# A change to a kernel

A Trainium2 kernel in Tile. Each change is traced through the code before it is run; then its result is given, and at the end why.

## The inputs

From the reference program:

~~~python
D_MODEL = 1024
BATCH = 1
SEQ = 1024
DEPTH = 2
RET_HEADS = 4
RET_DK = 64
RET_DV = 128
RET_CHUNK = 128
RET_THETA = 10000.0
DSA_HEADS = 8
DSA_KV_HEADS = 2
DSA_DH = 64
DSA_ROT = DSA_DH // 4
ROPE_THETA = 500000.0
IDX_HEADS = 4
IDX_DH = 64
IDX_ROT = IDX_DH // 4
TOPK_MAX = 256
Q_BLOCK = 128
GLA_HEADS = 4
GLA_DK = 64
GLA_DV = 128
GLA_RANK = 16
GLA_TAU = 16.0
GLA_CHUNK = 64
N_BRANCH = 3
RMS_EPS = 1e-6
RET_W = RET_HEADS * RET_DV
DSA_W = DSA_HEADS * DSA_DH
GLA_W = GLA_HEADS * GLA_DV
IN_WIDTH = sum(w for _, w in IN_SPLITS)
kernel_name = "hybrid_retention_dsa_gla_gated_merge"
_drawn_inputs = setup_inputs
def setup_inputs(seed: int = 0) -> dict:
    key = jax.random.key(seed)
    ks = jax.random.split(key, 16)
    D = D_MODEL
    nrm = jax.random.normal
    x = nrm(ks[0], (BATCH, SEQ, D), jnp.float32)
    c = nrm(ks[1], (BATCH, D), jnp.float32)
    positions = (jnp.arange(SEQ, dtype=jnp.int32)[None, :]
                 + jax.random.randint(ks[2], (BATCH, 1), 0, 4096, dtype=jnp.int32))
    ada_w = nrm(ks[3], (DEPTH, D, 3 * D), jnp.float32) * (0.1 * D ** -0.5)
    ada_b = nrm(ks[4], (DEPTH, 3 * D), jnp.float32) * 0.02
    pre_norm = 1.0 + 0.05 * nrm(ks[5], (DEPTH, D), jnp.float32)
    post_norm = 1.0 + 0.05 * nrm(ks[6], (DEPTH, D), jnp.float32)
    w_in = nrm(ks[7], (DEPTH, D, IN_WIDTH), jnp.float32) * (D ** -0.5)
    gla_w_lr = nrm(ks[8], (DEPTH, GLA_RANK, GLA_HEADS * GLA_DK), jnp.float32) * (GLA_RANK ** -0.5)
    gla_b_lr = 0.1 * nrm(ks[9], (DEPTH, GLA_HEADS * GLA_DK), jnp.float32)
    w_br_ret = nrm(ks[10], (DEPTH, RET_W, D), jnp.float32) * (RET_W ** -0.5)
    w_br_dsa = nrm(ks[11], (DEPTH, DSA_W, D), jnp.float32) * (DSA_W ** -0.5)
    w_br_gla = nrm(ks[12], (DEPTH, GLA_W, D), jnp.float32) * (GLA_W ** -0.5)
    w_out = nrm(ks[13], (DEPTH, D, D), jnp.float32) * (D ** -0.5)
    return {"x": x, "c": c, "positions": positions, "ada_w": ada_w, "ada_b": ada_b,
            "pre_norm": pre_norm, "post_norm": post_norm, "w_in": w_in,
            "gla_w_lr": gla_w_lr, "gla_b_lr": gla_b_lr, "w_br_ret": w_br_ret,
            "w_br_dsa": w_br_dsa, "w_br_gla": w_br_gla, "w_out": w_out}
def setup_inputs(seed=0):
    import zlib
    import numpy as np
    out = dict(_drawn_inputs(seed))
    spreads = {}
    factors = {'pre_norm': 5.45,
     'post_norm': 8.0,
     'gla_w_lr': 7.748,
     'gla_b_lr': 49.143,
     'w_br_dsa': 5.296}
    for name, (base, spread) in spreads.items():
        noise = np.random.default_rng([zlib.crc32(name.encode()), seed]).standard_normal(out[name].shape)
        drawn = base * np.exp(spread * noise) if base else spread * noise
        out[name] = __import__('jax').numpy.asarray(drawn.astype(out[name].dtype))
    for name, factor in factors.items():
        out[name] = (out[name] * factor).astype(out[name].dtype)
    return out
~~~

## The kernel

This version passes the check below. Parts that the changes do not touch are left out, as marked.

~~~python
import math
from contextlib import ExitStack
import concourse.bass as bass
import concourse.tile as tile
from concourse import mybir
from concourse._compat import with_exitstack
FT = mybir.dt.float32
FR = mybir.dt.float32r
BF = mybir.dt.bfloat16
U8 = mybir.dt.uint8
I32 = mybir.dt.int32
AF = mybir.ActivationFunctionType
OP = mybir.AluOpType
S = 1024
TOPK = 256
D = 1024
NB = 8
DEPTH = 2
# ... lines 19 to 21 left out
C_DQ, C_DK, C_DG = 1536, 2048, 2304
C_IQ, C_GQ, C_GK, C_GV, C_GG, C_GA, C_MG = 2816, 3140, 3396, 3652, 4164, 4676, 4692
# ... lines 24 to 59 left out
def tile_trunk(ctx: ExitStack, tc: tile.TileContext, x, c, positions, ada_w, ada_b, pre_norm, post_norm,
               w_in, gla_w_lr, gla_b_lr, w_br_ret, w_br_dsa, w_br_gla, w_out, kconst, kmask, out, dbg=None,
               depth=DEPTH):
    nc = tc.nc
    V, A, G, T, SY = nc.vector, nc.scalar, nc.gpsimd, nc.tensor, nc.sync
    PS = bass.MemoryType.PSUM
    def tap(name, ap):
        if dbg and name in dbg:
            SY.dma_start(dbg[name], ap)
    consts = ctx.enter_context(tc.tile_pool(name="consts", bufs=1))
    hpool = ctx.enter_context(tc.tile_pool(name="hpool", bufs=1))
    ring = ctx.enter_context(tc.tile_pool(name="ring", bufs=4))
    small = ctx.enter_context(tc.tile_pool(name="small", bufs=1))
    dram = ctx.enter_context(tc.tile_pool(name="dram", bufs=1, space=bass.MemoryType.DRAM))
    psum = ctx.enter_context(tc.tile_pool(name="psum", bufs=1, space=PS))
# ... lines 75 to 81 stand in the diff
        return psum.tile([128, 512], FT, tag="sc", bufs=2, name="sc")
    kc = consts.tile([128, K_END], FT, name="kc")
    SY.dma_start(kc, kconst)
    km = consts.tile([128, 512], U8, name="km")
    ident = kc[:, K_ID:K_ID + 128]
    negh = consts.tile([128, 32], FT, name="negh")
# ... lines 88 to 93 left out
    cau_inv = consts.tile([128, 128], FT, name="cau_inv")
    V.tensor_scalar(cau_inv, kc[:, K_CAU:K_CAU + 128], INVIS, None, op0=OP.mult)
    sn = consts.tile([128, NB, 40], FT, name="sn")
    nsn = consts.tile([128, NB, 40], FT, name="nsn")
    cs = consts.tile([128, NB, 40], FT, name="cs")
    hTh = hpool.tile([128, 8, S], FR, name="hTh")
# ... lines 100 to 110 stand in the diff
    V.tensor_copy(km, kmf)
    pi = p0.tile([128, NB], I32, name="pi")
    SY.dma_start(pi, positions.rearrange("o (b p) -> p (o b)", p=128), allow_slow_non_contiguous=True)
    pf = p0.tile([128, NB], FT, name="pf")
    V.tensor_copy(pf, pi)
    ang = p0.tile([128, NB, 40], FT, name="ang")
    V.tensor_tensor(out=ang, in0=pf[:, :, None].to_broadcast([128, NB, 40]),
                    in1=kc[:, None, K_FR:K_FR + 40].to_broadcast([128, NB, 40]), op=OP.mult)
    kk = p0.tile([128, NB, 40], FT, name="kk")
    V.tensor_scalar(kk, ang, 1.0 / TWO_PI, None, op0=OP.mult)
    V.tensor_scalar(kk, kk, MAGIC, None, op0=OP.add)
    V.tensor_scalar(kk, kk, MAGIC, None, op0=OP.subtract)
# ... lines 123 to 125 left out
    A.activation(sn, ang, AF.Sin)
    A.activation(ang, ang, AF.Abs)
    A.activation(cs, ang, AF.Sin, bias=halfpi, scale=-1.0)
    V.tensor_scalar(nsn, sn, -1.0, None, op0=OP.mult)
    tap("sn", sn)
# ... lines 131 to 175 stand in the diff
        return got
    def mm3(ps, ah, al, bh, bl, start, stop):
        T.matmul(ps, ah, bh, start=start, stop=False)
        T.matmul(ps, ah, bl, start=False, stop=False)
        T.matmul(ps, al, bh, start=False, stop=stop)
# ... lines 181 to 197 stand in the diff
    def make_h(pl, b, xt, rA, rS):
        ht = pl.tile([128, D], FT, tag="hht", bufs=1, name="hht")
        ss = pl.tile([128, 1], FT, tag="hss", bufs=2, name="hss")
        A.activation(ht, xt, AF.Square, accum_out=ss)
        rr = pl.tile([128, 1], FT, tag="hrr", bufs=2, name="hrr")
        rsq(rr, ss, 1, 1.0 / D, EPS)
        V.scalar_tensor_tensor(ht, xt, rr, rA, op0=OP.mult, op1=OP.mult)
        G.tensor_add(ht, ht, rS)
        tap(f"h{b}", ht)
        for hf in range(2):
            ps = tpp()
            for k in range(4):
                T.transpose(ps[:, blk(k)], ht[:, blk(hf * 4 + k)], ident)
            ks = slice(hf * 4, hf * 4 + 4)
            pv = ps.rearrange("p (k n) -> p k n", k=4)
            A.copy(hTh[:, ks, blk(b)], pv)
            V.tensor_sub(hTl[:, ks, blk(b)], pv, hTh[:, ks, blk(b)].bitcast(FT))
    def load_row(pl, l, i, tag):
        t = pl.tile([128, D], FT, tag=tag, bufs=1, name=tag)
        SY.dma_start(t, row_of(rows[l, i, :]))
        return t
    def rope16(pl, X, nh, b):
        t = pl.tile([128, 8, 2, 8], FT, tag="rt16", bufs=2, name="rt16")[:, :nh]
        def tb(tab):
            return tab[:, b, None, 32:40].to_broadcast([128, nh, 8])
        G.tensor_mul(t[:, :, 0, :], X[:, :, 8:16], tb(nsn))
        G.tensor_mul(t[:, :, 1, :], X[:, :, 0:8], tb(sn))
# ... lines 225 to 239 stand in the diff
            T.transpose(ps[:, blk(s)], wn[:, blk(s)], ident)
# ... lines 241 to 299 stand in the diff
            ps3 = tpp()
            for a in range(2):
# ... lines 302 to 322 stand in the diff
                n = min(512, N - c0)
                for h in range(4):
# ... lines 325 to 331 stand in the diff
                        V.scalar_tensor_tensor(w[:, c0:c0 + n], r[:, :n], wh, w[:, c0:c0 + n],
                                               op0=OP.mult, op1=OP.add)
# ... lines 334 to 359 stand in the diff
                V.tensor_tensor(out=rb[:, :, 1, :], in0=pv[:, :, 0, :],
                                in1=sn[:, p, None, 0:32].to_broadcast([128, 4, 32]), op=OP.mult)
                G.tensor_add(ra, ra, rb)
                rf = ra.rearrange("p h a d -> p (h a d)")
                ps2 = tpp()
                T.transpose(ps2[:, 0:128], rf[:, 0:128], ident)
                T.transpose(ps2[:, 128:256], rf[:, 128:256], ident)
                A.copy(qT[:, blk(p)], ps2[:, 0:128])
                A.copy(kT[:, blk(p)], ps2[:, 128:256])
                for s in range(2):
                    V.tensor_scalar(kd[:, p, s * 64:(s + 1) * 64], rf[:, 128 + s * 64:192 + s * 64],
                                    kc[:, K_TE + 2 * g + s:K_TE + 2 * g + s + 1], None, op0=OP.mult)
            wv = wload(wl, [(C_RV + g * 256, 256)])
# ... lines 373 to 378 stand in the diff
                for s in range(2):
                    T.matmul(sp[s][:, 0:128], kT[s * 64:(s + 1) * 64, blk(p)], qT[s * 64:(s + 1) * 64, blk(p)],
                             start=True, stop=True)
                at = pr.tile([128, 256], FT, tag="at", bufs=2, name="at")
# ... lines 383 to 392 stand in the diff
                        T.matmul(op[s][:, 0:128], qd[s * 64:(s + 1) * 64, :], st[s * 64:(s + 1) * 64, :],
                                 start=False, stop=True)
                if p < NB - 1:
                    kv = scp()
                    for s in range(2):
                        T.matmul(kv[s * 64:(s + 1) * 64, 0:128], kd[:, p, s * 64:(s + 1) * 64], vo[:, p, blk(s)],
                                 start=True, stop=True)
                    sn_ = pr.tile([128, 128], FT, tag="st", bufs=2, name="st")
                    if p == 0:
                        V.tensor_copy(sn_, kv[:, 0:128])
                    else:
# ... lines 404 to 448 stand in the diff
                T.matmul(ps, wlr[:, blk(g)], aT[:, hs], start=True, stop=True)
                V.tensor_scalar(mn[:, hs], ps, blr[:, g:g + 1], 0.0, op0=OP.add, op1=OP.min)
                A.activation(ab[:, hs], ps, AF.Abs, bias=blr[:, g:g + 1])
            A.activation(ab, ab, AF.Exp, scale=-1.0)
            A.activation(ab, ab, AF.Ln, bias=1.0)
            V.tensor_sub(mn, mn, ab)
# ... lines 455 to 476 stand in the diff
                qs = slice(o0, o0 + 256)
                bq = bc[:, qs]
                X = pg.tile([128, 6, 256], FT, tag="X", bufs=1, name="X")
                for n, h in enumerate(LEVELS):
                    e = pg.tile([128, 256], FT, tag="e", bufs=2, name="e")
# ... lines 482 to 493 left out
                kd = pg.tile([128, 256], FT, tag="kd", bufs=2, name="kd")
# ... lines 495 to 499 left out
                for p2 in range(2):
                    p = qq * 2 + p2
                    pb = slice(p2 * 128, (p2 + 1) * 128)
# ... lines 503 to 524 left out
                    for s in range(2):
# ... lines 526 to 530 left out
                                     Xb.rearrange("p (n a h) -> p n a h", a=2, h=h)[:, :, 1, :], start=True, stop=True)
                        T.matmul(sp[:, 384:512], kT[rs, p * 128:(p + 1) * 128], qT[rs, p * 128:(p + 1) * 128],
                                 start=True, stop=True)
                        for n, h in enumerate(LEVELS):
                            hh = lambda ap: ap.rearrange("p (n h) -> p n h", h=h)
# ... lines 536 to 542 stand in the diff
                        for c in range(2):
                            if sts[c] is None:
# ... lines 545 to 565 stand in the diff
        kth = pd.tile([128, 2, S], FR, name="kth")
        ktl = pd.tile([128, 2, S], FR, name="ktl")
        v2 = pd.tile([128, NB, 2, 2, 64], FR, name="v2")
        den = pd.tile([128, NB, 8], FT, name="den")
        pe = pool(f"pe{l}")
        wk = wload(wl, [(C_DK, 256)])
        for p in range(NB):
# ... lines 573 to 576 left out
            pv = ps[:, 128:256].rearrange("p (h d) -> p h d", h=2)
            A.copy(v2[:, p, :, 0, :], pv)
            V.tensor_sub(v2[:, p, :, 1, :], pv, v2[:, p, :, 0, :].bitcast(FT))
            hl = pe.tile([128, 2, 2, 2, 64], FT, tag="khl", bufs=2, name="khl")
# ... lines 581 to 588 left out
            A.copy(ktl[:, :, blk(p)], ps2[:, 256:512].rearrange("p (n k) -> p n k", n=2))
        for cq in range(2):
            wq = wload(wl, [(C_DQ + cq * 256, 256)])
            for p in range(NB):
                ps = nat(wq, p, 256)
# ... lines 594 to 609 stand in the diff
            for _ in range(TOPK // 8):
                V.max(m8, w)
                V.match_replace(w, m8, w, TAKEN)
            V.tensor_scalar(w, w, TAKEN, NEG, op0=OP.not_equal, op1=OP.mult)
        def attend(i):
            N = (i + 1) * 128
            qn = qo[:, i, :].rearrange("p (h d) -> p h d", d=64)
            hl = pb.tile([128, 8, 2, 64], FT, tag="qhl", bufs=1, name="qhl")
            A.copy(hl[:, :, 0, :].bitcast(FR), qn)
            G.tensor_sub(hl[:, :, 1, :], qn, hl[:, :, 0, :])
            qs_ = pb.tile([128, 8, 128], FR, tag="qs", bufs=1, name="qs")
            for n in range(2):
                ps = tpp()
                for g in range(4):
# ... lines 624 to 630 stand in the diff
                    mx = pb.tile([128, 4], FT, tag="mx", bufs=4, name="mx")
                    nch = (N + 511) // 512
                    for c in range(nch):
                        w = min(512, N - c * 512)
                        ks = slice(c * 512, c * 512 + w)
# ... lines 636 to 659 left out
                A.copy(ot, O)
                on = tpp()
                for g in range(4):
                    T.matmul(on[:, g * 64:(g + 1) * 64], ot[:, blk(g)], kc[:, K_SEL:K_SEL + 64], start=True, stop=True)
                rd = pb.tile([128, 4], FT, tag="rd", bufs=2, name="rd")
# ... lines 665 to 690 stand in the diff
        yh, yl = [], []
        for k in range(8):
# ... lines 693 to 714 stand in the diff
        pw = pool(f"pw{l}")
        last = l == depth - 1
        rG = load_row(pw, l, 2, "rG")
        if not last:
            rA, rS = load_row(pw, l + 1, 1, "rA"), load_row(pw, l + 1, 0, "rS")
        for hf in range(2):
            if hf:
                yh, yl = [], []
                for k in range(8):
                    a = py.tile([128, 512], FR, tag="yh", bufs=8, name="yh")
                    b = py.tile([128, 512], FR, tag="yl", bufs=8, name="yl")
# ... lines 726 to 728 left out
                    yl.append(b)
            y2 = pw.tile([128, 4, D], FT, tag="y2", bufs=1, name="y2")
            ss = pw.tile([128, 4, 4], FT, tag="yss", bufs=2, name="yss")
            for ct_ in range(4):
                w = wload(w_out[l], [(ct_ * 256, 256)])
# ... lines 734 to 741 stand in the diff
                    sq = pw.tile([128, 256], BF, tag="ysq", bufs=1, name="ysq")
                    A.activation(sq, ps[:, :256], AF.Square, accum_out=ss[:, p, ct_:ct_ + 1])
                    if ct_ == 3:
                        b = hf * 4 + p
# ... lines 746 to 748 left out
                        xt = pw.tile([128, D], FT, tag="xt", bufs=2, name="xt")
# ... lines 750 to 761 left out
def kernel(**inputs):
# ... lines 763 to 769 left out
    for name, a in data:
        arrays[f"in_{name}"] = a
        args.append(nc.dram_tensor(f"in_{name}", a.shape, mybir.dt.from_np(a.dtype), kind="ExternalInput").ap())
    args.append(nc.dram_tensor("out_0", (1, S, D), FT, kind="ExternalOutput").ap())
# ... lines 774 to 777 left out
~~~

## The check

Each version is built for the chip and then run in the instruction-level simulator with its race detector on. The run must end, and the outputs must be finite and agree with the reference within bounds. A version can fail by a data race, a semaphore race, a deadlock, NaN or inf, wrong values, a read of memory that it has not written, or a refusal by the build. The simulator fills memory that was never written with NaN and refuses most reads of bytes that still belong to an earlier tile. Tile gives a tile its slot at its first write; tiles of one tag take their slots in the order in which the code first writes them, while other ready work may be reordered; a deadlock over slots is found when the kernel is built. The race detector takes semaphore waits and drains, with what follows from them, as order. Queue order serves between TensorE's matmuls and transposes, except in the row-tile case below; on another engine it does not order a compute instruction's write after an earlier compute instruction's read, whatever the distance. It also counts as data races, when nothing orders them, two engines on one PSUM bank and 32-partition quadrant, reads included; two matmuls from different row tiles of one tiling mode into one bank and quadrant; and two Pool instructions in which different Q7 cores both read or both write the same 16 partitions, the cores being counted from each operand's start partition. A wait on an engine's compute instruction covers its earlier compute instructions. Most reads of SBUF or PSUM bytes last written under another tensor's name are refused, padding included.

## Change 1, to the kernel above

~~~diff
--- before.py
+++ after.py
@@ -75,7 +75,9 @@
     def pool(name, bufs=1, side=None):
         return tc.alloc_tile_pool(name=name, bufs=bufs, side=side, reuse_waits="tile")
     def acc():
-        return psum.tile([128, 512], FT, tag="acc", bufs=4, name="acc")
+        return psum.tile([128, 512], FT, tag="acc", bufs=3, name="acc")
+    def otp():
+        return psum.tile([128, 512], FT, tag="o", bufs=1, name="o")
     def tpp():
         return psum.tile([128, 512], FT, tag="tp", bufs=2, name="tp")
     def scp():
@@ -100,11 +102,15 @@
     hTl = hpool.tile([128, 8, S], FR, name="hTl")
     yscr = dram.tile([2, 8, 128, S], FT, name="yscr")
     xscr = dram.tile([NB, 128, D], FT, name="xscr")
+    mscr = dram.tile([8, 128, S], FT, name="mscr")
     gscr = dram.tile([NB, 128, 512], FT, name="gscr")
     rows = dram.tile([DEPTH, 3, D], FT, name="rows")
     def rsq(dst, ssq, n, mul, eps):
         G.tensor_scalar(dst, ssq, mul, eps, op0=OP.mult, op1=OP.add)
         G.tensor_tensor(out=dst, in0=dst, in1=negh[:, :n], op=OP.pow)
+    ones = consts.tile([128, 128], FT, name="ones")
+    V.memset(ones, 1.0)
+    th = consts.tile([128, 8], FT, name="th")
     p0 = pool("p0")
     kmf = p0.tile([128, 512], FT, name="kmf")
     SY.dma_start(kmf, kmask)
@@ -131,45 +137,49 @@
     tap("cs", cs)
     ct = p0.tile([128, 8], FT, name="ct")
     SY.dma_start(ct, c.rearrange("o (k p) -> p (o k)", p=128), allow_slow_non_contiguous=True)
-    th = p0.tile([128, 8], FT, name="th")
     A.activation(th, ct, AF.Tanh, scale=0.5)
     V.scalar_tensor_tensor(th, th, 1.0, ct, op0=OP.add, op1=OP.mult)
     V.tensor_scalar(th, th, 0.5, None, op0=OP.mult)
     def row_of(ap):
         return bass.AP(tensor=ap.tensor, offset=ap.offset, ap=[[0, 128], [1, D]])
-    for l in range(depth):
-        for part in (1, 0, 2):
-            ps = (acc(), acc())
-            for k in range(8):
-                aw = p0.tile([128, D], FT, name="aw", bufs=6)
-                SY.dma_start(aw, ada_w[l, k * 128:(k + 1) * 128, part * D:(part + 1) * D])
-                for hf in range(2):
-                    T.matmul(ps[hf], th[:, k:k + 1].to_broadcast([128, 128]), aw[:, hf * 512:(hf + 1) * 512],
-                             start=k == 0, stop=k == 7)
-            br = p0.tile([128, D], FT, name="br", bufs=2)
-            SY.dma_start(br, row_of(ada_b[l, part * D:(part + 1) * D]))
-            gn = p0.tile([128, D], FT, name="gn", bufs=2)
-            if part:
-                SY.dma_start(gn, row_of((pre_norm if part == 1 else post_norm)[l]))
-            for hf in range(2):
-                s = slice(hf * 512, (hf + 1) * 512)
-                V.scalar_tensor_tensor(br[:, s], ps[hf], 1.0 if part == 1 else 0.0, br[:, s], op0=OP.add, op1=OP.add)
-            if part:
-                V.tensor_mul(br, br, gn)
-            SY.dma_start(rows[l, part:part + 1, :], br[0:1, :])
-    p0.release()
-    def wload(src, segs, nk=8, pl=None, width=256):
-        pl = pl or ring
+    rA = p0.tile([128, D], FT, name="rA")
+    rS = p0.tile([128, D], FT, name="rS")
+    bA = p0.tile([128, D], FT, name="bA")
+    bS = p0.tile([128, D], FT, name="bS")
+    gA = p0.tile([128, D], FT, name="gA")
+    aS = p0.tile([128, D], FT, name="aS")
+    pA = (acc(), acc())
+    for k in range(8):
+        aw = p0.tile([128, 2 * D], FT, name="aw", bufs=3)
+        SY.dma_start(aw, ada_w[0, k * 128:(k + 1) * 128, 0:2 * D])
+        for hf in range(2):
+            T.matmul(pA[hf], th[:, k:k + 1].to_broadcast([128, 128]), aw[:, D + hf * 512:D + (hf + 1) * 512],
+                     start=k == 0, stop=k == 7)
+        if k:
+            V.scalar_tensor_tensor(aS, aw[:, 0:D], th[:, k:k + 1], aS, op0=OP.mult, op1=OP.add)
+        else:
+            V.tensor_scalar(aS, aw[:, 0:D], th[:, 0:1], None, op0=OP.mult)
+    SY.dma_start(bA, row_of(ada_b[0, D:2 * D]))
+    SY.dma_start(gA, row_of(pre_norm[0]))
+    SY.dma_start(bS, row_of(ada_b[0, 0:D]))
+    for hf in range(2):
+        s = slice(hf * 512, (hf + 1) * 512)
+        V.scalar_tensor_tensor(rA[:, s], pA[hf], 1.0, bA[:, s], op0=OP.add, op1=OP.add)
+        pS = tpp()
+        T.matmul(pS, ones, aS[:, s], start=True, stop=True)
+        V.tensor_add(rS[:, s], pS, bS[:, s])
+    V.tensor_mul(rA, rA, gA)
+    def wload(src, segs, nk=8, width=256):
         got = []
-        for q in range(nk // 4):
-            raw = pl.tile([128, 4, width], FT, tag="raw", bufs=3, name="raw")
+        for q in range(nk // 2):
+            raw = ring.tile([128, 2, width], FT, tag="raw", bufs=3, name="raw")
             off = 0
             for c0, n in segs:
                 SY.dma_start(raw[:, :, off:off + n],
-                             src[q * 512:(q + 1) * 512, c0:c0 + n].rearrange("(k p) n -> p k n", p=128))
+                             src[q * 256:(q + 1) * 256, c0:c0 + n].rearrange("(k p) n -> p k n", p=128))
                 off += n
-            hi = pl.tile([128, 4, width], FR, tag="whi", bufs=4, name="whi")
-            lo = pl.tile([128, 4, width], FR, tag="wlo", bufs=4, name="wlo")
+            hi = ring.tile([128, 2, width], FR, tag="whi", bufs=6, name="whi")
+            lo = ring.tile([128, 2, width], FR, tag="wlo", bufs=6, name="wlo")
             A.copy(hi[:, :, :off], raw[:, :, :off])
             G.tensor_sub(lo[:, :, :off], raw[:, :, :off], hi[:, :, :off].bitcast(FT))
             got.append((hi, lo))
@@ -181,17 +191,17 @@
     def nat(w, p, n):
         ps = acc()
         for k in range(8):
-            hi, lo = w[k // 4]
+            hi, lo = w[k // 2]
             mm3(ps[:, :n], hTh[:, k, p * 128:(p + 1) * 128], hTl[:, k, p * 128:(p + 1) * 128],
-                hi[:, k % 4, :n], lo[:, k % 4, :n], k == 0, k == 7)
+                hi[:, k % 2, :n], lo[:, k % 2, :n], k == 0, k == 7)
         return ps
-    def trans(w, cb):
-        ps = (acc(), acc())
+    def trans(w, cb, hf):
+        ps = acc()
+        cs_ = slice(cb * 128, (cb + 1) * 128)
+        hs = slice(hf * 512, (hf + 1) * 512)
         for k in range(8):
-            hi, lo = w[k // 4]
-            for hf in range(2):
-                mm3(ps[hf], hi[:, k % 4, cb * 128:(cb + 1) * 128], lo[:, k % 4, cb * 128:(cb + 1) * 128],
-                    hTh[:, k, hf * 512:(hf + 1) * 512], hTl[:, k, hf * 512:(hf + 1) * 512], k == 0, k == 7)
+            hi, lo = w[k // 2]
+            mm3(ps, hi[:, k % 2, cs_], lo[:, k % 2, cs_], hTh[:, k, hs], hTl[:, k, hs], k == 0, k == 7)
         return ps
     def blk(p):
         return slice(p * 128, (p + 1) * 128)
@@ -225,15 +235,6 @@
         G.tensor_mul(X[:, :, 0:8], X[:, :, 0:8], tb(cs))
         G.tensor_mul(X[:, :, 8:16], X[:, :, 8:16], tb(cs))
         G.tensor_add(X[:, :, 0:16], X[:, :, 0:16], t.rearrange("p h a b -> p h (a b)"))
-    def gate_part(pl, w, brh, brl, kb0, p, o2, r2):
-        ps = nat(w, p, 256)
-        t = pl.tile([128, 256], FT, tag="gt", bufs=2, name="gt")
-        A.activation(t, ps[:, :256], AF.Tanh, scale=0.5)
-        V.scalar_tensor_tensor(t, t, 1.0, ps[:, :256], op0=OP.add, op1=OP.mult)
-        for s in range(2):
-            V.scalar_tensor_tensor(t[:, blk(s)], o2[:, blk(s)], r2[:, s:s + 1], t[:, blk(s)],
-                                   op0=OP.mult, op1=OP.mult)
-        to_br(t, brh, brl, kb0, p)
     def to_br(wn, brh, brl, kb0, p):
         ps = tpp()
         for s in range(2):
@@ -241,59 +242,85 @@
         pv = ps[:, :256].rearrange("p (k n) -> p k n", k=2)
         A.copy(brh[:, kb0:kb0 + 2, blk(p)], pv)
         V.tensor_sub(brl[:, kb0:kb0 + 2, blk(p)], pv, brh[:, kb0:kb0 + 2, blk(p)].bitcast(FT))
-    def merge(pl, l, i, wbr, brh, brl, sink, nt=4):
+    def gates(pl, wG, cb, hf):
+        gp = trans(wG, cb, hf)
+        t = pl.tile([128, 512], FT, tag="mt", bufs=4, name="mt")
+        A.activation(t, gp, AF.Tanh, scale=0.5)
+        return t
+    def branch(wB, cb, hf, brh, brl):
+        zp = acc()
+        cs_ = slice(cb * 128, (cb + 1) * 128)
+        hs = slice(hf * 512, (hf + 1) * 512)
+        for k in range(4):
+            hi, lo = wB[k // 2]
+            mm3(zp, hi[:, k % 2, cs_], lo[:, k % 2, cs_], brh[:, k, hs], brl[:, k, hs], k == 0, k == 3)
+        return zp
+    def merge(pl, l, i, wbr, brh, brl, dst):
         for dp in range(4):
             wG = wload(w_in[l], [(C_MG + i * D + dp * 256, 256)])
-            wB = wload(wbr[l], [(dp * 256, 256)], nk=4)[0]
+            wB = wload(wbr[l], [(dp * 256, 256)], nk=4)
+            ts = [gates(pl, wG, cb, hf) for cb in range(2) for hf in range(2)]
             for cb in range(2):
-                gp = trans(wG, cb)
-                ts = []
                 for hf in range(2):
-                    t = pl.tile([128, 512], FT, tag="mt", bufs=nt, name="mt")
-                    A.activation(t, gp[hf], AF.Tanh, scale=0.5)
-                    ts.append(t)
-                zp = (acc(), acc())
-                cs_ = slice(cb * 128, (cb + 1) * 128)
-                for k in range(4):
-                    for hf in range(2):
-                        hs = slice(hf * 512, (hf + 1) * 512)
-                        mm3(zp[hf], wB[0][:, k, cs_], wB[1][:, k, cs_], brh[:, k, hs], brl[:, k, hs], k == 0, k == 3)
-                for hf in range(2):
-                    sink(dp * 2 + cb, hf, ts[hf], zp[hf])
-    def spill(pl, i):
-        def f(d, hf, t, z):
-            u = pl.tile([128, 512], FT, tag="mu", bufs=4, name="mu")
-            V.scalar_tensor_tensor(u, t, 1.0, z, op0=OP.add, op1=OP.mult)
-            SY.dma_start(yscr[i, d, :, hf * 512:(hf + 1) * 512], u)
-        return f
-    ph = pool("ph")
-    rA, rS = load_row(ph, 0, 1, "rA"), load_row(ph, 0, 0, "rS")
+                    z = branch(wB, cb, hf, brh, brl)
+                    u = pl.tile([128, 512], FT, tag="mu", bufs=2, name="mu")
+                    V.scalar_tensor_tensor(u, ts[cb * 2 + hf], 1.0, z, op0=OP.add, op1=OP.mult)
+                    SY.dma_start(dst[dp * 2 + cb, :, hf * 512:(hf + 1) * 512], u)
+    def cond_row(pl, l, part):
+        gain = {1: pre_norm, 2: post_norm}.get(part)
+        for cg in range(4):
+            c0 = part * D + cg * 256
+            a_ = pl.tile([128, 256], FT, tag="ca", bufs=2, name="ca")
+            for q in range(4):
+                raw = pl.tile([128, 2, 256], FT, tag="craw", bufs=2, name="craw")
+                SY.dma_start(raw, ada_w[l, q * 256:(q + 1) * 256, c0:c0 + 256].rearrange("(k p) n -> p k n", p=128))
+                for j in range(2):
+                    t_ = th[:, q * 2 + j:q * 2 + j + 1]
+                    if q or j:
+                        V.scalar_tensor_tensor(a_, raw[:, j, :], t_, a_, op0=OP.mult, op1=OP.add)
+                    else:
+                        V.tensor_scalar(a_, raw[:, j, :], t_, None, op0=OP.mult)
+            ps = tpp()
+            T.matmul(ps[0:1, 0:256], ones[:, 0:1], a_, start=True, stop=True)
+            b_ = pl.tile([1, 256], FT, tag="cb", bufs=2, name="cb")
+            SY.dma_start(b_, ada_b[l:l + 1, c0:c0 + 256])
+            V.scalar_tensor_tensor(b_, ps[0:1, 0:256], 1.0 if part == 1 else 0.0, b_, op0=OP.add, op1=OP.add)
+            if part:
+                g_ = pl.tile([1, 256], FT, tag="cg", bufs=2, name="cg")
+                SY.dma_start(g_, gain[l:l + 1, cg * 256:(cg + 1) * 256])
+                V.tensor_mul(b_, b_, g_)
+            SY.dma_start(rows[l, part:part + 1, cg * 256:(cg + 1) * 256], b_)
     for b in range(NB):
-        xt = ph.tile([128, D], FT, tag="xt", bufs=3, name="xt")
+        xt = p0.tile([128, D], FT, tag="xt", bufs=3, name="xt")
         SY.dma_start(xt, x[0, b * 128:(b + 1) * 128, :])
-        make_h(ph, b, xt, rA, rS)
-    ph.release()
+        make_h(p0, b, xt, rA, rS)
+    p0.release()
     for l in range(depth):
         wl = w_in[l]
         ga = small.tile([128, NB, 16], FT, name="ga")
         psc = pool(f"psc{l}")
         mk = [cau_bf[:, 128:256], cau_bf] + [psc.tile([128, (i + 1) * 128], FT, name=f"mk{i}") for i in range(2, NB)]
-        pk = pool(f"pk{l}")
+        pk = pool(f"pk{l}", side="right")
         ksh = pk.tile([128, S], FR, name="ksh")
         ksl = pk.tile([128, S], FR, name="ksl")
         qst = pk.tile([128, NB - 2, 4, 128], FR, name="qst")
         wts = pk.tile([128, NB, 4], FT, name="wts")
-        pi_ = pool(f"pi{l}")
+        pr = pool(f"pr{l}")
+        rset = []
+        for g in range(2):
+            rset.append((pr.tile([128, S], FT, name=f"qT{g}"), pr.tile([128, S], FT, name=f"kT{g}"),
+                         pr.tile([128, NB, 128], FT, name=f"kd{g}"), pr.tile([128, NB, 256], FT, name=f"vo{g}")))
         wK = wload(wl, [(C_IQ + 256, 68), (C_GA, 16)])
-        for p in range(NB):
+        wQ = wload(wl, [(C_IQ, 256)])
+        def idx_k(p):
             ps = nat(wK, p, 84)
-            n_ = pi_.tile([128, 84], FT, tag="in", bufs=2, name="in")
+            n_ = pk.tile([128, 84], FT, tag="in", bufs=2, name="in")
             A.copy(n_, ps[:, :84])
             X = n_[:, 0:64].rearrange("p (h d) -> p h d", d=64)
-            rope16(pi_, X, 1, p)
+            rope16(pk, X, 1, p)
             V.tensor_scalar(wts[:, p, :], n_[:, 64:68], 0.0625, None, op0=OP.mult)
             V.tensor_copy(ga[:, p, :], n_[:, 68:84])
-            h2 = pi_.tile([128, 2, 2, 64], FT, tag="ih2", bufs=2, name="ih2")
+            h2 = pk.tile([128, 2, 2, 64], FT, tag="ih2", bufs=2, name="ih2")
             kb_ = X.to_broadcast([128, 2, 64])
             V.tensor_copy(h2[:, 0].bitcast(FR), kb_)
             V.tensor_sub(h2[:, 1], kb_, h2[:, 0])
@@ -302,21 +329,20 @@
                 T.transpose(ps3[:, blk(a)], h2[:, a].rearrange("p a d -> p (a d)"), ident)
             A.copy(ksh[:, blk(p)], ps3[:, 0:128])
             A.copy(ksl[:, blk(p)], ps3[:, 128:256])
-        wQ = wload(wl, [(C_IQ, 256)])
-        for p in range(2, NB):
+        def idx_q(p):
             ps = nat(wQ, p, 256)
-            n_ = pi_.tile([128, 256], FT, tag="iq", bufs=2, name="iq")
+            n_ = pk.tile([128, 256], FT, tag="iq", bufs=2, name="iq")
             A.copy(n_, ps[:, :256])
             X = n_.rearrange("p (h d) -> p h d", d=64)
-            rope16(pi_, X, 4, p)
-            hl = pi_.tile([128, 4, 2, 64], FT, tag="ihl", bufs=2, name="ihl")
+            rope16(pk, X, 4, p)
+            hl = pk.tile([128, 4, 2, 64], FT, tag="ihl", bufs=2, name="ihl")
             V.tensor_copy(hl[:, :, 0, :].bitcast(FR), X)
             V.tensor_sub(hl[:, :, 1, :], X, hl[:, :, 0, :])
             ps2 = tpp()
             for h in range(4):
                 T.transpose(ps2[:, blk(h)], hl[:, h].rearrange("p a d -> p (a d)"), ident)
             A.copy(qst[:, p - 2], ps2.rearrange("p (h n) -> p h n", h=4))
-        for i in range(2, NB):
+        def idx_scores(i):
             w = mk[i]
             N = (i + 1) * 128
             for c0 in range(0, N, 512):
@@ -325,7 +351,7 @@
                     ps = scp()
                     T.matmul(ps[:, :n], qst[:, i - 2, h], ksh[:, c0:c0 + n], start=True, stop=False)
                     T.matmul(ps[:, :n], qst[:, i - 2, h], ksl[:, c0:c0 + n], start=False, stop=True)
-                    r = pi_.tile([128, 512], FT, tag="tr", bufs=2, name="tr")
+                    r = pk.tile([128, 512], FT, tag="tr", bufs=2, name="tr")
                     A.activation(r[:, :n], ps[:, :n], AF.Relu)
                     wh = wts[:, i, h:h + 1]
                     if h:
@@ -334,26 +360,30 @@
                     else:
                         V.tensor_scalar(w[:, c0:c0 + n], r[:, :n], wh, None, op0=OP.mult)
             V.tensor_add(w[:, N - 128:N], w[:, N - 128:N], cau_inv)
-        pi_.release()
+        for p in range(4):
+            idx_k(p)
+        for p in range(2, 4):
+            idx_q(p)
+        for p in range(4, NB):
+            idx_k(p)
+        for p in range(4, NB):
+            idx_q(p)
+        for i in range(2, NB):
+            idx_scores(i)
         pk.release()
-        br = pool(f"brr{l}")
+        br = pool(f"brr{l}", side="right")
         brh = br.tile([128, 4, S], FR, name="brh")
         brl = br.tile([128, 4, S], FR, name="brl")
-        pr = pool(f"pr{l}")
-        for g in range(2):
-            qT = pr.tile([128, S], FT, tag="qT", name="qT")
-            kT = pr.tile([128, S], FT, tag="kT", name="kT")
-            kd = pr.tile([128, NB, 128], FT, tag="kd", name="kd")
-            vo = pr.tile([128, NB, 256], FT, tag="vo", name="vo")
-            ssq = pr.tile([128, NB, 2], FT, tag="ssq", name="ssq")
-            rr = pr.tile([128, NB, 2], FT, tag="rr", name="rr")
+        def ret_proj(g):
+            qT, kT, kd, vo = rset[g]
             wq = wload(wl, [(C_RQ + g * 128, 128), (C_RK + g * 128, 128)])
             for p in range(NB):
                 ps = nat(wq, p, 256)
                 pv = ps[:, :256].rearrange("p (h a d) -> p h a d", h=4, a=2)
                 ra = pr.tile([128, 4, 2, 32], FT, tag="ra", bufs=2, name="ra")
                 rb = pr.tile([128, 4, 2, 32], FT, tag="rb", bufs=2, name="rb")
-                V.tensor_tensor(out=ra.rearrange("p h a d -> p (h a) d"), in0=ps[:, :256].rearrange("p (x d) -> p x d", d=32),
+                V.tensor_tensor(out=ra.rearrange("p h a d -> p (h a) d"),
+                                in0=ps[:, :256].rearrange("p (x d) -> p x d", d=32),
                                 in1=cs[:, p, None, 0:32].to_broadcast([128, 8, 32]), op=OP.mult)
                 V.tensor_tensor(out=rb[:, :, 0, :], in0=pv[:, :, 1, :],
                                 in1=nsn[:, p, None, 0:32].to_broadcast([128, 4, 32]), op=OP.mult)
@@ -373,6 +403,10 @@
             for p in range(NB):
                 ps = nat(wv, p, 256)
                 A.copy(vo[:, p, :], ps[:, :256])
+        def ret_scan(g):
+            qT, kT, kd, vo = rset[g]
+            ssq = pr.tile([128, NB, 2], FT, name=f"ssq{g}")
+            rr = pr.tile([128, NB, 2], FT, name=f"rr{g}")
             st = None
             for p in range(NB):
                 sp = (scp(), scp())
@@ -383,10 +417,10 @@
                 for s in range(2):
                     V.tensor_mul(at[:, blk(s)], sp[s][:, 0:128],
                                  kc[:, K_DEC + (2 * g + s) * 128:K_DEC + (2 * g + s + 1) * 128])
-                qd = pr.tile([128, 128], FT, tag="qd", bufs=2, name="qd")
                 if p:
+                    qd = pr.tile([128, 128], FT, tag="qd", bufs=2, name="qd")
                     G.tensor_mul(qd, qT[:, blk(p)], kc[:, K_QD + g * 128:K_QD + (g + 1) * 128])
-                op = (tpp(), tpp())
+                op = (otp(), tpp())
                 for s in range(2):
                     T.matmul(op[s][:, 0:128], at[:, blk(s)], vo[:, p, blk(s)], start=True, stop=p == 0)
                     if p:
@@ -404,45 +438,59 @@
                         V.scalar_tensor_tensor(sn_, st, kc[:, K_CD + g:K_CD + g + 1], kv[:, 0:128],
                                                op0=OP.mult, op1=OP.add)
                     st = sn_
-                sq = pr.tile([128, 128], FT, tag="sq", bufs=2, name="sq")
+                sq = pr.tile([128, 128], BF, tag="sq", bufs=1, name="sq")
                 for s in range(2):
                     A.activation(sq, op[s][:, 0:128], AF.Square, accum_out=ssq[:, p, s:s + 1])
                 for s in range(2):
                     A.copy(vo[:, p, blk(s)], op[s][:, 0:128])
                 rsq(rr[:, p, :], ssq[:, p, :], 2, 4.0 / 128, 4 * EPS)
+            return rr
+        def head_gate(pl, wg, p, o2, r2, dst):
+            ps = nat(wg, p, 256)
+            t = pl.tile([128, 256], FT, tag="gt", bufs=2, name="gt")
+            A.activation(t, ps[:, :256], AF.Tanh, scale=0.5)
+            V.scalar_tensor_tensor(t, t, 1.0, ps[:, :256], op0=OP.add, op1=OP.mult)
+            dst = t if dst is None else dst
+            for s in range(2):
+                V.scalar_tensor_tensor(dst[:, blk(s)], o2[:, blk(s)], r2[:, s:s + 1], t[:, blk(s)],
+                                       op0=OP.mult, op1=OP.mult)
+            return dst
+        def ret_gate(g, rr):
+            vo = rset[g][3]
             wg = wload(wl, [(C_RG + g * 256, 256)])
             for p in range(NB):
-                gate_part(pr, wg, brh, brl, 2 * g, p, vo[:, p, :], rr[:, p, :])
+                to_br(head_gate(pr, wg, p, vo[:, p, :], rr[:, p, :], None), brh, brl, 2 * g, p)
+        ret_proj(0)
+        r0 = ret_scan(0)
+        ret_proj(1)
+        r1 = ret_scan(1)
+        ret_gate(0, r0)
+        ret_gate(1, r1)
         tap("ret", brh.bitcast(FT))
         pr.release()
-        pm = pool(f"pm{l}")
-        merge(pm, l, 0, w_br_ret, brh, brl, spill(pm, 0))
-        pm.release()
-        br.release()
-        br = pool(f"brg{l}")
-        brh = br.tile([128, 4, S], FR, name="brh")
-        brl = br.tile([128, 4, S], FR, name="brl")
+        pv = [pool(f"pva{l}"), None]
         pg = pool(f"pg{l}")
-        wlr = pg.tile([16, 256], FT, name="wlr")
-        SY.dma_start(wlr, gla_w_lr[l])
-        blr = pg.tile([128, 2], FT, name="blr")
-        SY.dma_start(blr, gla_b_lr[l].rearrange("(g p) -> p g", p=128), allow_slow_non_contiguous=True)
-        ats = [pg.tile([128, 2, 128], FT, name=f"ats{i}") for i in range(2)]
-        for a_ in ats:
-            V.memset(a_, 0.0)
-        for g in range(2):
-            aT = pg.tile([16, S], FT, tag="vo", name="aT")
+        p1 = pg
+        def gla_proj(g, pl):
+            aT = pv[g].tile([16, S], FT, tag="vo", name="aT")
             for hf in range(2):
                 ps = tpp()
                 for p in range(4):
                     T.transpose(ps[0:16, blk(p)], ga[:, hf * 4 + p, :], ident)
                 A.copy(aT[:, hf * 512:(hf + 1) * 512], ps[0:16, :])
+            bc = pl.tile([128, S], FT, tag="bc", name="bc")
+            mn = pl.tile([128, S], FT, tag="qT", name="mn")
+            ab = pl.tile([128, S], FT, tag="kT", name="ab")
+            if g == 0:
+                wlr = pg.tile([16, 256], FT, name="wlr")
+                SY.dma_start(wlr, gla_w_lr[l])
+                blr = pg.tile([128, 2], FT, name="blr")
+                SY.dma_start(blr, gla_b_lr[l].rearrange("(g p) -> p g", p=128), allow_slow_non_contiguous=True)
+                gl_.extend((wlr, blr))
+            wlr, blr = gl_
             one = pg.tile([128, S], BF, tag="X", name="one")
             V.memset(one, 1.0)
             V.memset(one.rearrange("p (c t) -> p c t", t=64)[:, :, 0:1], 0.0)
-            bc = pg.tile([128, S], FT, tag="bc", name="bc")
-            mn = pg.tile([128, S], FT, tag="qT", name="mn")
-            ab = pg.tile([128, S], FT, tag="kT", name="ab")
             for hf in range(2):
                 hs = slice(hf * 512, (hf + 1) * 512)
                 ps = scp()
@@ -455,22 +503,25 @@
             V.tensor_tensor_scan(bc, one, mn, 0.0, op0=OP.mult, op1=OP.add)
             tap(f"bc{g}", bc)
             b3 = bc.rearrange("p (c t) -> p c t", t=64)
-            qT = pg.tile([128, S], FT, tag="qT", name="qT")
-            kT = pg.tile([128, S], FT, tag="kT", name="kT")
-            vo = pg.tile([128, NB, 256], FT, tag="vo", name="vo")
-            ssq = pg.tile([128, NB, 2], FT, tag="ssq", name="ssq")
-            rr = pg.tile([128, NB, 2], FT, tag="rr", name="rr")
-            eb = pg.tile([128, 16], FT, tag="eb", name="eb")
+            qT = pl.tile([128, S], FT, tag="qT", name="qT")
+            kT = pl.tile([128, S], FT, tag="kT", name="kT")
+            vo = pv[g].tile([128, NB, 256], FT, tag="vo", name="vo")
+            eb = pl.tile([128, 16], FT, tag="eb", name="eb")
             A.activation(eb, b3[:, :, 63], AF.Exp, scale=1.0 / 16)
             wq = wload(wl, [(C_GQ + g * 128, 128), (C_GK + g * 128, 128)])
             for cb, dst, sc_ in ((0, qT, 0.125), (1, kT, 1.0)):
-                pp = trans(wq, cb)
                 for hf in range(2):
-                    A.activation(dst[:, hf * 512:(hf + 1) * 512], pp[hf], AF.Copy, scale=sc_)
+                    A.activation(dst[:, hf * 512:(hf + 1) * 512], trans(wq, cb, hf), AF.Copy, scale=sc_)
             wv = wload(wl, [(C_GV + g * 256, 256)])
             for p in range(NB):
                 ps = nat(wv, p, 256)
                 A.copy(vo[:, p, :], ps[:, :256])
+            return bc, qT, kT, vo, eb
+        def gla_scan(g, got):
+            bc, qT, kT, vo, eb = got
+            b3 = bc.rearrange("p (c t) -> p c t", t=64)
+            ssq = pg.tile([128, NB, 2], FT, name=f"gssq{g}")
+            rr = pg.tile([128, NB, 2], FT, name=f"grr{g}")
             st = None
             for qq in range(4):
                 o0 = qq * 256
@@ -536,7 +587,7 @@
                             V.copy_predicated(at[:, s, :].rearrange("p (n a h) -> p n a h", a=2, h=h)[:, :, 1, :],
                                               hh(km[:, n * 64:(n + 1) * 64]), hh(sp[:, n * 64:(n + 1) * 64]))
                         V.copy_predicated(at[:, s, :], km[:, 384:512], sp[:, 384:512])
-                    op = (tpp(), tpp())
+                    op = (otp(), tpp())
                     for s in range(2):
                         rs = slice(s * 64, (s + 1) * 64)
                         T.matmul(op[s][:, 0:128], at[:, s, :], vo[:, p, blk(s)], start=True, stop=True)
@@ -545,21 +596,62 @@
                                 continue
                             T.matmul(op[s][c * 64:(c + 1) * 64, 0:128], qe[rs, p2 * 128 + c * 64:p2 * 128 + (c + 1) * 64],
                                      sts[c][rs, :], start=False, stop=True, skip_group_check=True)
-                    sq = pg.tile([128, 128], FT, tag="sq", bufs=2, name="sq")
+                    sq = pg.tile([128, 128], BF, tag="sq", bufs=1, name="sq")
                     for s in range(2):
                         A.activation(sq, op[s][:, 0:128], AF.Square, accum_out=ssq[:, p, s:s + 1])
                     for s in range(2):
                         A.copy(vo[:, p, blk(s)], op[s][:, 0:128])
                     rsq(rr[:, p, :], ssq[:, p, :], 2, 4.0 / 128, 4 * EPS)
+            return rr
+        def gla_gate(g, vo, rr):
             wg = wload(wl, [(C_GG + g * 256, 256)])
             for p in range(NB):
-                gate_part(pg, wg, brh, brl, 2 * g, p, vo[:, p, :], rr[:, p, :])
-        tap("gla", brh.bitcast(FT))
-        pg.release()
-        pm = pool(f"pn{l}")
-        merge(pm, l, 2, w_br_gla, brh, brl, spill(pm, 1))
+                head_gate(pg, wg, p, vo[:, p, :], rr[:, p, :], vo[:, p, :])
+        gl_ = []
+        ats = [pg.tile([128, 2, 128], FT, name=f"ats{i}") for i in range(2)]
+        for a_ in ats:
+            V.memset(a_, 0.0)
+        got0 = gla_proj(0, pg)
+        g0 = gla_scan(0, got0)
+        pm = pool(f"pm{l}", side="right")
+        merge(pm, l, 0, w_br_ret, brh, brl, yscr[0])
         pm.release()
         br.release()
+        pv[1] = pool(f"pvb{l}", side="right")
+        p1 = pool(f"p1{l}", side="right")
+        got1 = gla_proj(1, p1)
+        g1 = gla_scan(1, got1)
+        gla_gate(0, got0[3], g0)
+        for cq in range(2):
+            wg = wload(wl, [(C_DG + cq * 256, 256)])
+            for p in range(NB):
+                ps = nat(wg, p, 256)
+                t = p1.tile([128, 256], FT, tag="dgt", bufs=2, name="dgt")
+                A.activation(t, ps[:, :256], AF.Tanh, scale=0.5)
+                V.scalar_tensor_tensor(t, t, 1.0, ps[:, :256], op0=OP.add, op1=OP.mult)
+                SY.dma_start(gscr[p, :, cq * 256:(cq + 1) * 256], t)
+        gla_gate(1, got1[3], g1)
+        pg.release()
+        p1.release()
+        br = pool(f"brg{l}")
+        brh = br.tile([128, 4, S], FR, name="brh")
+        brl = br.tile([128, 4, S], FR, name="brl")
+        for g in range(2):
+            for p in range(NB):
+                to_br((got0, got1)[g][3][:, p, :], brh, brl, 2 * g, p)
+        tap("gla", brh.bitcast(FT))
+        pm = pool(f"pn{l}", side="right")
+        merge(pm, l, 2, w_br_gla, brh, brl, yscr[1])
+        pa = pool(f"pa{l}", side="right")
+        if l + 1 < depth:
+            cond_row(pa, l + 1, 1)
+            cond_row(pa, l + 1, 0)
+        cond_row(pa, l, 2)
+        pa.release()
+        pm.release()
+        pv[1].release()
+        br.release()
+        pv[0].release()
         po = pool(f"po{l}", side="right")
         qo = po.tile([128, NB, 512], FT, name="qo")
         pd = pool(f"pd{l}")
@@ -594,16 +686,9 @@
                 X = qo[:, p, cq * 256:(cq + 1) * 256]
                 A.copy(X, ps[:, :256])
                 rope16(pe, X.rearrange("p (h d) -> p h d", d=64), 4, p)
-        for cq in range(2):
-            wg = wload(wl, [(C_DG + cq * 256, 256)])
-            for p in range(NB):
-                ps = nat(wg, p, 256)
-                t = pe.tile([128, 256], FT, tag="gt", bufs=2, name="gt")
-                A.activation(t, ps[:, :256], AF.Tanh, scale=0.5)
-                V.scalar_tensor_tensor(t, t, 1.0, ps[:, :256], op0=OP.add, op1=OP.mult)
-                SY.dma_start(gscr[p, :, cq * 256:(cq + 1) * 256], t)
         pe.release()
         pb = pool(f"pb{l}")
+        pt = pool(f"pt{l}", side="right")
         def topk(i):
             w = mk[i]
             m8 = psc.tile([128, 8], FT, tag="m8", bufs=2, name="m8")
@@ -624,7 +709,7 @@
                     T.transpose(ps[:, blk(g)], hl[:, n * 4 + g].rearrange("p a d -> p (a d)"), ident)
                 A.copy(qs_[:, n * 4:n * 4 + 4, :], ps.rearrange("p (h n) -> p h n", h=4))
             for n in range(2):
-                O = acc()
+                O = otp()
                 for g in range(4):
                     h = n * 4 + g
                     P = pb.tile([128, S], FT, tag="P", bufs=3, name="P")
@@ -665,26 +750,31 @@
                 V.reciprocal(rd, den[:, i, n * 4:n * 4 + 4])
                 V.tensor_tensor(out=qn[:, n * 4:n * 4 + 4, :], in0=on[:, :256].rearrange("p (h d) -> p h d", d=64),
                                 in1=rd[:, :, None].to_broadcast([128, 4, 64]), op=OP.mult)
+            gt = pb.tile([128, 512], FT, tag="gt", bufs=2, name="gt")
+            SY.dma_start(gt, gscr[i])
+            G.tensor_mul(qo[:, i, :], qo[:, i, :], gt)
+        for i in range(2, NB):
+            topk(i)
         for i in range(NB):
-            if i >= 2:
-                topk(i)
             attend(i)
+        for dp in range(4):
+            wG = wload(wl, [(C_MG + D + dp * 256, 256)])
+            for hf in range(2):
+                for cb in range(2):
+                    t = gates(pt, wG, cb, hf)
+                    SY.dma_start(mscr[dp * 2 + cb, :, hf * 512:(hf + 1) * 512], t)
         tap("att", qo)
+        pt.release()
         pb.release()
         pd.release()
         psc.release()
         br = pool(f"brd{l}")
         brh = br.tile([128, 4, S], FR, name="brh")
         brl = br.tile([128, 4, S], FR, name="brl")
-        pz = pool(f"pz{l}")
         for p in range(NB):
-            gt = pz.tile([128, 512], FT, tag="gt", bufs=3, name="gt")
-            SY.dma_start(gt, gscr[p])
-            V.tensor_mul(gt, gt, qo[:, p, :])
             for cq in range(2):
-                to_br(gt[:, cq * 256:(cq + 1) * 256], brh, brl, 2 * cq, p)
+                to_br(qo[:, p, cq * 256:(cq + 1) * 256], brh, brl, 2 * cq, p)
         tap("dsa", brh.bitcast(FT))
-        pz.release()
         po.release()
         py = pool(f"py{l}", side="right")
         yT = py.tile([128, 8, 512], FT, name="yT")
@@ -693,22 +783,27 @@
             yh.append(py.tile([128, 512], FR, tag="yh", bufs=8, name="yh"))
             yl.append(py.tile([128, 512], FR, tag="yl", bufs=8, name="yl"))
         pm = pool(f"pq{l}")
-        def final(d, hf, t, z):
+        for hf in range(2):
             hs = slice(hf * 512, (hf + 1) * 512)
-            u = []
-            for i in range(2):
-                ut = pm.tile([128, 512], FT, tag=f"ul{i}", bufs=1, name=f"ul{i}")
-                SY.dma_start(ut, yscr[i, d, :, hs])
-                u.append(ut)
-            G.tensor_add(u[0], u[0], u[1])
-            V.scalar_tensor_tensor(t, t, 1.0, z, op0=OP.add, op1=OP.mult)
-            if hf:
-                G.tensor_add(yT[:, d, :], t, u[0])
-            else:
-                G.tensor_add(t, t, u[0])
-                A.copy(yh[d], t)
-                V.tensor_sub(yl[d], t, yh[d].bitcast(FT))
-        merge(pm, l, 1, w_br_dsa, brh, brl, final, nt=2)
+            for dp in range(4):
+                wB = wload(w_br_dsa[l], [(dp * 256, 256)], nk=4)
+                for cb in range(2):
+                    d = dp * 2 + cb
+                    u = []
+                    for i in range(3):
+                        ut = pm.tile([128, 512], FT, tag=f"ul{i}", bufs=3, name=f"ul{i}")
+                        SY.dma_start(ut, (mscr if i == 2 else yscr[i])[d, :, hs])
+                        u.append(ut)
+                    t = u[2]
+                    G.tensor_add(u[0], u[0], u[1])
+                    z = branch(wB, cb, hf, brh, brl)
+                    V.scalar_tensor_tensor(t, t, 1.0, z, op0=OP.add, op1=OP.mult)
+                    if hf:
+                        G.tensor_add(yT[:, d, :], t, u[0])
+                    else:
+                        G.tensor_add(t, t, u[0])
+                        A.copy(yh[d], t)
+                        V.tensor_sub(yl[d], t, yh[d].bitcast(FT))
         tap("yT", yT)
         pm.release()
         br.release()
@@ -734,8 +829,8 @@
                 for p in range(4):
                     ps = acc()
                     for k in range(8):
-                        hi, lo = w[k // 4]
-                        mm3(ps[:, :256], yh[k][:, blk(p)], yl[k][:, blk(p)], hi[:, k % 4, :], lo[:, k % 4, :],
+                        hi, lo = w[k // 2]
+                        mm3(ps[:, :256], yh[k][:, blk(p)], yl[k][:, blk(p)], hi[:, k % 2, :], lo[:, k % 2, :],
                             k == 0, k == 7)
                     dst = y2[:, p, ct_ * 256:(ct_ + 1) * 256]
                     V.tensor_copy(dst, ps[:, :256])
~~~

### Trace

1. The hunks, in order.
- `acc` drops from 4 to 3 bufs; new PSUM tag `o`, 1 buf.
- New DRAM `mscr`; `ones` and `th` go in `consts`.
- The conditioning for layer 0 is done in `p0` with `pA`, `aS`, `rA`, `rS`; the `rows` loop goes.
- `wload` makes pieces of 2 k-blocks: `nk // 2` tiles, `raw` 3 bufs, `whi`/`wlo` 6 bufs.
- `nat` and `trans` index `w[k // 2]`; `trans` does one half per call.
- `gates`, `branch`, `merge` and `cond_row` replace `gate_part`, the old merge and `spill`.
- The indexer becomes `idx_k`, `idx_q`, `idx_scores`, with a new call order, all temporaries in `pk` (right side).
- Retention and GLA are split into projection, scan and gate functions over new pools.
- Attention: `O = otp()`, the top-k first, gates stored to `mscr`; the final merge reads `mscr` and `yscr`.

2. PSUM count. `acc` 3 + `o` 1 + `tp` 2 + `sc` 2 = 8 tiles of 512 fp32, one 2 KiB bank each. The Trainium skill's PSUM page gives 8 banks per partition, so it fits exactly.

3. Conditioning. `aS` is first written at k=0 by `V.tensor_scalar`, then accumulated for k=1..7. `T.matmul(pS, ones, aS[:, s])` sums over the 128 partitions, which gives the full product over D in every row. `rA` is (pA + 1 + bA)·gA and `rS` is pS + bS, matching the old rows for parts 1 and 0. `th` is written before use under its own name. This closes.

4. Rows for later use. Layer 0's final part loads `rows[0, 2]`, `rows[1, 1]` and `rows[1, 0]`. `cond_row(pa, l + 1, 1)`, `cond_row(pa, l + 1, 0)` and `cond_row(pa, l, 2)` write all four 256-column pieces of each before that. Layer 1 needs only `rows[1, 2]`, written by its own call. Every row is written before its load.

5. Pool order. Left: `psc`, `pr`; `pr` goes, then `pva`, `pg`; `pg` goes, `brg`; `brg` and `pva` go; `pd`, `pe`. Right: `pk` released before `brr`; `pm` on `brr`; both go; `pvb`, `p1`; `p1` goes; `pn`, `pa`; `pa`, `pm`, `pvb` go; `po`, `pt`. Each release is of the top of its side. Names: `pv` is rebound at trunk level only in the DK loop, after `pv[0].release()`, and reset in the next layer.

6. Weight slots in the ordinary callers. A load with nk=8 writes four `whi` and four `wlo` tiles. In `merge`, `wG` takes 4 and `wB` (nk=4) takes 2: six of six. All `gates` calls come first in the code, then `branch`, and both sets fit together. Closed by the count.

7. Weight slots in the indexer. The lines are `wK = wload(wl, [(C_IQ + 256, 68), (C_GA, 16)])` and `wQ = wload(wl, [(C_IQ, 256)])`, then `idx_k(0..3)`, `idx_q(2..3)`, `idx_k(4..7)`, `idx_q(4..7)`. Together they need 8 `whi` tiles against 6 slots. wK[0..3] fill slots 0-3, wQ[0..1] fill 4-5. wQ[2] needs a slot back. wK[0] is read by `nat(wK, p, 84)` at k=0,1 for every p, so it is free only after `idx_k(7)`'s matmuls. `wlo` has the same count.
Does `idx_q(2)` need wQ[2]? `nat` runs k=0..7 with `w[k // 2]`, so k=4 reads wQ[2]. `idx_q(2)` therefore cannot finish before `idx_k(7)` has issued its matmuls, though the code puts it earlier.

8. Can reordering escape? Suppose the matmuls of `idx_k(4..7)` run ahead of the blocked part of `idx_q(2)`.
- `acc`: first writes go in code order, so `idx_q(2)` and `idx_q(3)` must take slots first (k=0..3 can run with wQ[0..1]). They hold 2 of 3. One `acc` slot is left for `idx_k(4)` onward.
- `idx_k(4)`: matmuls, then `A.copy(n_, ps[:, :84])` into tag `in` (2 bufs); the `acc` slot is freed.
- `idx_k(5)`: the same, taking the second `in` slot.
- `idx_k(6)`: the matmuls fill the last `acc` slot; its copy needs an `in` slot, which waits for the readers of `idx_k(4)`'s `n_`, `rope16` among them.
- `rope16(pk, X, 1, p)` first writes tag `rt16` (2 bufs). In code order the `rt16` tiles of `idx_q(2)` and `idx_q(3)` come before that of `idx_k(4)`. Theirs are first written after `A.copy(n_, ps[:, :256])` in `idx_q`, which needs the complete product.

So `idx_k(4)`'s rope waits for `idx_q(2)`, `idx_k(6)`'s copy waits for that rope, and `idx_k(7)` waits for an `acc` slot: 2 held by `idx_q`, 1 by `idx_k(6)`. `idx_q(2)` waits for wQ[2], which waits for `idx_k(7)`. The cycle is closed.

9. Could the bigger rings help? The four older `whi` users do not exist in layer 0; all six slots belong to wK and wQ. In the earlier version a load took 2 tiles of 4, so two loads fitted at once, and all of `idx_k` preceded `idx_q`. Neither holds here.

10. Remaining places, briefly. `to_br` reads `qo` on TensorE after `G.tensor_mul` on SBUF tiles, legal for Pool. `gscr` is stored well before `attend` loads it, and `mscr` before the final merge; Tile tracks both tiles. `sq` in BF is only a discarded output, its sum going to fp32 `ssq`. The SBUF total cannot be formed, since pools and lines are left out.

11. Weighing. The slot cycle of steps 7 and 8 does not depend on values or timing: eight tiles are demanded from six slots, with the release behind the user that waits. It sits in layer 0's first phase and is found when the kernel is built, before any run. No earlier fault was found. The forecast is a deadlock over the `whi`/`wlo` slots.

Verdict before the run: it deadlocks (chance of passing: 5 in 100).

### Result

The version deadlocked.

~~~text
DeadlockException: Deadlock detected!
Tile whi_449 (needed by I-451, InstTensorCopy from kernel.py::183) is waiting for a slot of tag 'whi' (without tag= or offset=, a tile's tag is its name) of pool 'ring' (bufs=6); all of that tag's slots are held by whi_410, whi_417, whi_424, whi_431, whi_437, whi_443.
Tile raw_1314 (needed by I-1315, InstDMACopy from kernel.py::178) is waiting for a slot of tag 'raw' (without tag= or offset=, a tile's tag is its name) of pool 'ring' (bufs=3); all of that tag's slots are held by raw_1307, raw_447, raw_453.
Tile acc_844 (needed by I-845, InstMatmult from kernel.py::188) is waiting for a slot of tag 'acc' (without tag= or offset=, a tile's tag is its name) of pool 'psum' (bufs=3); all of that tag's slots are held by acc_631, acc_673, acc_801.
Tile in_826 (needed by I-827, InstTensorCopy from kernel.py::318) is waiting for a slot of tag 'in' (without tag= or offset=, a tile's tag is its name) of pool 'pk0' (bufs=2); all of that tag's slots are held by in_740, in_783.
If the tiles on a line above must be live at the same time, raise bufs= for their tag or give some of them another tag.
  line 869, in kernel: with tile.TileContext(nc) as tc:
~~~

## Trying a fix

Steps 7 and 8 found this fault: whi_449 is wQ[2], and the six holders are wK[0..3] and wQ[0..1]. The acc, in and raw lines match that cycle. The interleaved calls set it off; every `idx_k` must come before the `wQ` load and `idx_q`.

~~~diff
--- before.py
+++ after.py
@@ -312,5 +312,4 @@
                          pr.tile([128, NB, 128], FT, name=f"kd{g}"), pr.tile([128, NB, 256], FT, name=f"vo{g}")))
         wK = wload(wl, [(C_IQ + 256, 68), (C_GA, 16)])
-        wQ = wload(wl, [(C_IQ, 256)])
         def idx_k(p):
             ps = nat(wK, p, 84)
@@ -361,11 +360,8 @@
                         V.tensor_scalar(w[:, c0:c0 + n], r[:, :n], wh, None, op0=OP.mult)
             V.tensor_add(w[:, N - 128:N], w[:, N - 128:N], cau_inv)
-        for p in range(4):
+        for p in range(NB):
             idx_k(p)
-        for p in range(2, 4):
-            idx_q(p)
-        for p in range(4, NB):
-            idx_k(p)
-        for p in range(4, NB):
+        wQ = wload(wl, [(C_IQ, 256)])
+        for p in range(2, NB):
             idx_q(p)
         for i in range(2, NB):
~~~

In code order all readers of wK now precede the third tile of wQ, so its slot comes back without any wQ product. The `rt16` and `acc` orders then agree with it. The printed loads elsewhere keep at most six tiles live, as in `merge`. No tile or byte is added. The remaining risk is a second fault that the deadlock hid, such as a space total or a race in the reworked pools, with several lines left out. Chance of passing: 77 in 100.

The patched version passed the check.

The run confirms that moving the `wQ` load and all `idx_q` calls behind `idx_k` removes the cycle; the two hunks were not tested alone, and the patched version was not run on a chip. It cures the fault and gives up the interleaved calls and the early `wQ` load in code order. "every `idx_k` must come before" is too strong: eight slots for each of `whi` and `wlo`, if SBUF has room for them, would also break the cycle. The raw line is no part of that cycle.

## Why change 1 failed

One tag's tiles take slots in the order of their first writes in the code, so a load of more tiles than the free slots waits for the last reader of an older one. That reader must not depend on the newer load. The rule comes from the stated check, and the message bears out the full slots. Before the change a load took two of four slots, and all `idx_k` calls stood before the `wQ` load.

On a chip. The build stops while the instructions are being ordered, so no program exists and nothing reaches a chip.

The trace in hindsight. The forecast was right, and steps 7 and 8 decided it; the passing run of the patched version agrees with them. Step 9 holds: `wK` and `wQ` are the first weight loads of layer 0, and both of its statements about the earlier version are true. Step 1 is wrong on one name: `gate_part` is replaced by `head_gate` with `to_br`, and neither of these is listed there; nothing in the forecast rests on that.
Step 8's link through `rt16` order is not named by the message; it explains why the two `in` tiles stay held and remains likely. The raw_1314 line, likely a later load held up behind the blocked ones, was not foreseen.

To carry over. When several loads share one tag and their users are interleaved, count the tiles of all loads live at once against `bufs`. If they exceed it, check whether the last reader of the tile whose slot is needed depends on a user of the tile that waits for it, through data or through the slot order of another tag.
